# A change to a kernel

A Trainium2 kernel in raw Bass. Each change is traced through the code before it is run; then its result is given, and at the end why.

## The inputs

From the reference program:

~~~python
D_MODEL = 1024
BATCH = 1
SEQ = 1024
DEPTH = 2
DEC_BATCH = 8
DEC_SEQ = 4
PAST_LEN = 2048
PAGE_SIZE = 128
N_MIXERS = 4
GROUP_W = D_MODEL // N_MIXERS
HEAD_DIM = 64
N_HEADS = GROUP_W // HEAD_DIM
CONV_W = 3
DIL_PAIRS = ((128, 1), (512, 4), (2048, 16))
DIL_BLOCK = 128
MAX_WINDOW = 2048
DSA_TOPK = 256
DSA_QBLOCK = 128
IDX_HEADS = 4
IDX_DIM = 32
CHUNK = 128
GMLP_GROUPS = 4
ROPE_THETA = 500000.0
ROPE_FRAC = 4
D_FF = -(-8 * D_MODEL // (3 * 256)) * 256
EPS = 1e-6
SPLIT_SIZES = (GROUP_W,) * 9 + (IDX_HEADS * IDX_DIM, IDX_DIM, IDX_HEADS) + (GROUP_W,) * 2
PROJ_COLS = sum(SPLIT_SIZES)
ATTN_SCALE = HEAD_DIM ** -0.5
kernel_name = "hymba_conv_dilated_dsa_gmlp_step"
_drawn_inputs = setup_inputs
def setup_inputs(seed: int = 0) -> dict:
    key = jax.random.key(seed)
    ks = jax.random.split(key, 24)
    n_pages = PAST_LEN // PAGE_SIZE
    n_pool = (5 * DEC_BATCH * n_pages) // 4
    wb = min(MAX_WINDOW, PAST_LEN)
    def nrm(k, shape, s=1.0):
        return s * jax.random.normal(k, shape, jnp.float32)
    perm = jax.random.permutation(ks[8], n_pool)
    page_table = perm[:DEC_BATCH * n_pages].reshape(DEC_BATCH, n_pages).astype(jnp.int32)
    return {
        "x_prompt": nrm(ks[0], (BATCH, SEQ, D_MODEL)),
        "x_sample": nrm(ks[1], (DEC_BATCH, DEC_SEQ, D_MODEL)),
        "cache_conv_a": nrm(ks[2], (DEPTH, DEC_BATCH, CONV_W - 1, GROUP_W)),
        "cache_k_b": nrm(ks[3], (DEPTH, DEC_BATCH, wb, N_HEADS, HEAD_DIM)),
        "cache_v_b": nrm(ks[4], (DEPTH, DEC_BATCH, wb, N_HEADS, HEAD_DIM)),
        "cache_k_c": nrm(ks[5], (DEPTH, n_pool, PAGE_SIZE, N_HEADS, HEAD_DIM)),
        "cache_v_c": nrm(ks[6], (DEPTH, n_pool, PAGE_SIZE, N_HEADS, HEAD_DIM)),
        "cache_kidx_c": nrm(ks[7], (DEPTH, n_pool, PAGE_SIZE, IDX_DIM)),
        "page_table": page_table,
        "w_in": nrm(ks[9], (DEPTH, D_MODEL, PROJ_COLS), D_MODEL ** -0.5),
        "conv_w_a": nrm(ks[10], (DEPTH, CONV_W, GROUP_W), 0.5),
        "ln_g_d": 1.0 + nrm(ks[11], (DEPTH, GROUP_W), 0.05),
        "ln_b_d": nrm(ks[12], (DEPTH, GROUP_W), 0.02),
        "w_s_d": nrm(ks[13], (DEPTH, GMLP_GROUPS, CHUNK, CHUNK), CHUNK ** -0.5),
        "b_s_d": 1.0 + nrm(ks[14], (DEPTH, GMLP_GROUPS, CHUNK), 0.1),
        "w_o": nrm(ks[15], (DEPTH, D_MODEL, D_MODEL), D_MODEL ** -0.5),
        "w_gate": nrm(ks[16], (DEPTH, D_MODEL, D_FF), D_MODEL ** -0.5),
        "w_up": nrm(ks[17], (DEPTH, D_MODEL, D_FF), D_MODEL ** -0.5),
        "w_down": nrm(ks[18], (DEPTH, D_FF, D_MODEL), D_FF ** -0.5),
        "g_pre_mix": 1.0 + nrm(ks[19], (DEPTH, D_MODEL), 0.05),
        "g_post_mix": 1.0 + nrm(ks[20], (DEPTH, D_MODEL), 0.05),
        "g_pre_ffn": 1.0 + nrm(ks[21], (DEPTH, D_MODEL), 0.05),
        "g_post_ffn": 1.0 + nrm(ks[22], (DEPTH, D_MODEL), 0.05),
    }
def setup_inputs(seed=0):
    import zlib
    import numpy as np
    out = dict(_drawn_inputs(seed))
    spreads = {}
    factors = {'ln_b_d': 2.872}
    for name, (base, spread) in spreads.items():
        noise = np.random.default_rng([zlib.crc32(name.encode()), seed]).standard_normal(out[name].shape)
        drawn = base * np.exp(spread * noise) if base else spread * noise
        out[name] = __import__('jax').numpy.asarray(drawn.astype(out[name].dtype))
    for name, factor in factors.items():
        out[name] = (out[name] * factor).astype(out[name].dtype)
    return out
~~~

## The kernel

This version passes the check below. Parts that the changes do not touch are left out, as marked.

~~~python
from contextlib import ExitStack, contextmanager
import numpy as np
import concourse.bass as bass
from concourse import mybir
ALU = mybir.AluOpType
ACT = mybir.ActivationFunctionType
AX = mybir.AxisListType
F32 = mybir.dt.float32
BF16 = mybir.dt.bfloat16
I32 = mybir.dt.int32
F32R = mybir.dt.float32r
P = 128
D = 1024
DEPTH = 2
SEQ = 1024
DB, DT = 8, 4
PAST = 2048
PAGE = 128
PAGES = PAST // PAGE
POOL_PAGES = 5 * DB * PAGES // 4
GW = 256
# ... lines 22 to 32 left out
KC = D // P
FC = FF // P
NS = DB * DT
TILES = SEQ // P + 1
PT = SEQ // P
T = SEQ + NS
TH = T // 3
NBANK = 8
C_AH, C_AB, C_AC, C_BQ, C_BK, C_BV, C_CQ, C_CK, C_CV = (i * GW for i in range(9))
C_IX = 9 * GW
IXW = IXH * IXD + IXD + IXH
C_DU = C_IX + IXW
C_DV = C_DU + GW
# ... lines 46 to 50 left out
BLOCKS = [[(C_IX, IXW)], [(C_CV, GW)], [(C_CQ, GW)], [(C_CK, GW)], [(C_DV, GW)], [(C_AH, P), (C_AC, P)], [(C_AH + P, P), (C_AC + P, P)],
          [(C_BQ, GW)], [(C_BK, GW)], [(C_BV, GW)], [(C_AB, GW)], [(C_DU, GW)]]
KIN = PAST // 512 * DB * P
PAGES_AT = 170720
EARLY_END = PAGES_AT + 4 * (KIN + 2 * KC * GW + P + NS + P + NS + 4 * len(SLOTS))
SBUF_END = 229344
def tok(n):
    return P if n < PT else NS
def cols(n):
    return slice(n * P, n * P + tok(n))
# ... lines 61 to 105 left out
    for name, half in (("rope_h", HD // 8), ("rope_i", IXD // 8)):
# ... lines 107 to 117 left out
def program(nc, io):
    nc.disable_value_cache = True
    with ExitStack() as es:
        es.enter_context(small(nc))
        c = Shared()
        c.nc, c.io, c.tag = nc, io, ""
        def sb(name, shape, dt=F32, stack=es):
            return stack.enter_context(nc.sbuf_tensor(name + c.tag, shape, dt))
        def sem(name):
            s = es.enter_context(nc.semaphore(name))
            return s
        @contextmanager
        def phase():
            with ExitStack() as st:
                c.phase_sems = []
                c.layer_sem = lambda name: c.phase_sems.append(st.enter_context(nc.semaphore(name + c.tag))) or c.phase_sems[-1]
# ... lines 134 to 139 left out
        c.sb = sb
        c.ps = es.enter_context(nc.psum_tensor("ps", [P, NBANK, 512], F32))
        c.xpark = nc.dram_tensor("xpark", (P, KC * T), F32, kind="Internal").ap()
        c.ident = sb("ident", [P, P])
# ... lines 144 to 148 left out
        c.xT = sb("xT", [P, KC, T])
# ... lines 150 to 154 left out
        early_buffers(c, sem)
        with phase() as st:
            load_x(c, st)
        for layer in range(DEPTH):
            c.l, c.tag = layer, f"_{layer}"
            with ExitStack() as st_mix:
                mixer_buffers(c, st_mix)
                with ExitStack() as st_in:
                    c.sb("early_place", [P, (EARLY_END - PAGES_AT) // 4 - KIN], stack=st_in)
                    with phase() as st:
                        mix_in(c, st)
                with phase() as st:
# ... lines 167 to 174 stand in the diff
    at = lambda p_: slice(PIECES[p_][0] * P, min(PIECES[p_][1] * P, T))
    wide = lambda p_: at(p_).stop - at(p_).start
    xt = nc.alloc_sbuf_tensor_at("x_tok", [P, TILES, D], F32, offset=c.m_at)
    W_SQ = 4
    sb = lambda n, shape, dt=F32: c.sb(n, shape, dt, stack=st)
    sb("x_tok_place", [P, 1024])
    page_step, places, tables = sb("page_step", [P, 1]), sb("places", [1, DB * PAGES]), sb("tables", [1, DB * PAGES], I32)
    g, sq, rstd = sb("first_g", [P, KC]), sb("first_sq", [P, W_SQ, 3 * P]), sb("first_rstd", [P, 2, 3 * P])
    assert nc.sbuf_base <= PAGES_AT
    s = lambda n: c.layer_sem(f"x_{n}")
    x_in = [s(f"in{n}") for n in range(TILES)]
    ident_in, table_in, g_in, rope_in, ones_set, placed, spread, rows_set, turned, kept_dve, kept_act, squared, summed, rooted, inverted, h_done, parked = (
# ... lines 187 to 189 left out
    with nc.Block() as block:
        @block.sync
        def _(sp):
            sp.dma_start(tables[:, :], io["page_table"].rearrange("b p -> (b p)").rearrange("(o n) -> o n", o=1)).then_inc(table_in, 16)
            sp.dma_start(page_step[:, :], io["page_step"]).then_inc(table_in, 16)
            sp.dma_start(c.ident[:, :], io["ident"]).then_inc(ident_in, 16)
            for n in range(TILES):
                src = io["x_prompt"][0, n * P:n * P + P, :] if n < PT else io["x_sample"].rearrange("b t d -> (b t) d")
                sp.dma_start(xt[:tok(n), n, :], src).then_inc(x_in[n], 16)
            sp.dma_start(g[:, :], gain(io["g_pre_mix"], 0)).then_inc(g_in, 16)
            load_columns(c, sp, 0, 0)
            load_columns(c, sp, 1, 0)
            load_index_constants(c, sp)
            sp.dma_start(c.rope_h[:, :, :], io["rope_h"].rearrange("p (n w) -> p n w", n=TILES)).then_inc(rope_in, 16)
            sp.dma_start(c.rope_i[:, :, :], io["rope_i"].rearrange("p (n w) -> p n w", n=TILES)).then_inc(rope_in, 16)
            for p_, (_, end) in enumerate(PIECES):
                sp.wait_ge(kept_dve, end)
                sp.wait_ge(kept_act, end)
                sp.dma_start(c.xpark.rearrange("p (k t) -> p k t", k=KC)[:, :, at(p_)], xT[:, :, at(p_)]).then_inc(parked, 16)
            sp.wait_ge(rope_in, 32)
            sp.wait_ge(parked, 48)
        @block.gpsimd
        def _(pool):
            pool.memset(c.ones[:, :], 1.0).then_inc(ones_set, 1)
            pool.memset(c.eps[:, :], EPS).then_inc(ones_set, 1)
            pool.wait_ge(rows_set, 4)
            for i in range(DB * PAGES // 4):
                gather_index_page(c, pool, i, c.page_rows)
        @block.tensor
        def _(pe):
            def turn(*tiles):
                for n in tiles:
                    m = tok(n)
                    pe.wait_ge(x_in[n], 16)
                    for half in range(2):
                        i = 2 * n + half
                        if i >= NB_TURN:
                            j = i - NB_TURN
                            pe.wait_ge(kept_act if j % 2 else kept_dve, j // 2 + 1)
# ... lines 229 to 231 left out
                        ins.then_inc(turned, 1)
# ... lines 233 to 240 left out
            pe.matmul(ps[:, 7, 0:DB * PAGES], c.ones[0:1, :], places[:, :], start=True, stop=True).then_inc(spread, 1)
# ... lines 242 to 249 left out
        def _(act):
            def keep(*tiles):
                for n in tiles:
                    act.wait_ge(turned, 2 * n + 2)
                    act.activation(xT[:, 4:8, cols(n)], ps[:, (2 * n + 1) % NB_TURN, :].rearrange("p (k t) -> p k t", k=4)[:, :, 0:tok(n)],
                                   ACT.Copy).then_inc(kept_act, 1)
            def square(p_):
                act.wait_ge(kept_dve, PIECES[p_][1])
                act.wait_ge(kept_act, PIECES[p_][1])
                for k in range(KC):
                    if KC * p_ + k >= W_SQ:
                        act.wait_ge(summed, KC * p_ + k - W_SQ + 1)
                    act.activation(sq[:, k % W_SQ, 0:wide(p_)], xT[:, k, at(p_)], ACT.Square).then_inc(squared, 1)
            def root(p_):
                act.wait_ge(summed, KC * p_ + KC)
                if p_ == 2:
                    act.wait_ge(h_done, KC)
                act.activation(rstd[:, p_ % 2, 0:wide(p_)], ps[:, 6, 0:wide(p_)], ACT.Sqrt, bias=c.eps[:, 0:1], scale=1.0 / D).then_inc(rooted, 1)
            act.wait_ge(ones_set, 2)
            keep(0, 1, 2, 3)
            square(0)
            root(0)
            keep(4, 5, 6)
            square(1)
            root(1)
            keep(7, 8)
            square(2)
            root(2)
        @block.vector
        def _(dve):
            def keep(*tiles):
                for n in tiles:
                    dve.wait_ge(turned, 2 * n + 1)
                    dve.tensor_copy(xT[:, 0:4, cols(n)], ps[:, 2 * n % NB_TURN, :].rearrange("p (k t) -> p k t", k=4)[:, :, 0:tok(n)]).then_inc(kept_dve, 1)
            def first_h(p_):
                r = rstd[:, p_ % 2, 0:wide(p_)]
                dve.wait_ge(rooted, p_ + 1)
                dve.reciprocal(r, r).then_inc(inverted, 1)
                dve.wait_ge(inverted, p_ + 1)
                dve.wait_ge(g_in, 16)
                for k in range(KC):
                    dve.scalar_tensor_tensor(out=hT[:, k, at(p_)], in0=xT[:, k, at(p_)], scalar=g[:, k:k + 1], in1=r,
                                             op0=ALU.mult, op1=ALU.mult).then_inc(h_done, 1)
            dve.wait_ge(table_in, 32)
            dve.tensor_copy(places[:, :], tables[:, :]).then_inc(placed, 1)
            dve.wait_ge(spread, 1)
            for q in range(4):
                rows = slice(32 * q, 32 * q + 32)
                dve.tensor_scalar(c.page_rows[rows, :], ps[rows, 7, 0:DB * PAGES].rearrange("p (e q) -> p e q", q=4)[:, :, q],
                                  float(PAGE // 4), page_step[rows, 0:1], ALU.mult, ALU.add).then_inc(rows_set, 1)
            dve.wait_ge(rows_set, 4)
            dve.tensor_scalar(c.rows_next[:, :], c.page_rows[:, :], (DEPTH - 1) * POOL_PAGES * PAGE // 4, None, ALU.add)
            keep(0, 1, 2, 3, 4)
            first_h(0)
            keep(5, 6, 7)
# ... lines 305 to 361 stand in the diff
    def sb(name, shape, dt=F32):
        return c.sb(name, shape, dt, stack=st)
    c.kT = {"b": c.xT[:, 0:2, :], "c": c.xT[:, 2:4, :]}
    c.qiT = c.xT[:, 4, :]
    c.kiT = c.xT[:, 5, :]
    c.acT = c.xT[:, 6:8, :]
    c.v = {"b": sb("v_b", [P, TILES, GW]), "c": sb("v_c", [P, TILES, GW])}
    c.chunk = {"b": 2, "c": 4}
    c.wi = sb("wi", [P, TILES, IXH])
# ... lines 371 to 377 left out
def early_buffers(c, sem):
    at = [PAGES_AT]
    def place(name, shape):
        t = c.nc.alloc_sbuf_tensor_at(name, shape, F32, offset=at[0])
        at[0] += 4 * int(np.prod(shape[1:]))
        return t
# ... lines 384 to 389 left out
    c.w_in = [sem(f"w_in{i}") for i in range(2)]
    c.ki_sem, c.const_in = [sem(f"ki_in{ch}") for ch in range(PAST // 512)], sem("ix_const_in")
    c.early_sems = [*c.w_in, *c.ki_sem, c.const_in]
    c.wo_raw = c.nc.alloc_sbuf_tensor_at("wo_raw", [P, KC, D], F32, offset=c.m_at + 8 * KC * T + 4 * KC * D)
    c.wo_in = [sem(f"wo_in{k}") for k in range(KC)]
def load_columns(c, sp, g, l):
    w_all, o = c.io["w_in"][l].rearrange("(k p) n -> p k n", p=P), 0
    for a, w in BLOCKS[g]:
        sp.dma_start(c.W[:, g % 2, :, o:o + w], w_all[:, :, a:a + w]).then_inc(c.w_in[g % 2], 16)
        o += w
def load_index_constants(c, sp):
    for dst, name in ((c.causal[:, :], "causal"), (c.rep_heads[:, :], "rep_heads"), (c.sum_heads[:, :], "sum_heads"), (c.new_ok[:, :], "new_ok"),
                      (c.bounds[:, :, :].rearrange("p q r -> p (q r)"), "count_bounds")):
        sp.dma_start(dst, c.io[name]).then_inc(c.const_in, 16)
def load_output_rows(c, sp, k):
    sp.dma_start(c.wo_raw[:, k, :], c.io["w_o"][c.l][k * P:(k + 1) * P, :]).then_inc(c.wo_in[k], 16)
def gather_index_page(c, pool, i, rows):
    page_keys = c.io["cache_kidx_c"].rearrange("l g (j c) d -> (l g j) (c d)", c=4)
    ch, b = i // DB, i % DB
    e = b * (PAST // 512) + ch
    pool.indirect_dma_start(c.ki_in[:, ch, b, :], None, page_keys,
                            bass.IndirectOffsetOnAxis(ap=rows[:, e:e + 1], axis=0)).then_inc(c.ki_sem[ch], 16)
def mask_at(n):
    return slice(P * n * (n + 1) // 2, P * (n + 1) * (n + 2) // 2)
def mix_in(c, st):
    nc, io, ps, hT, l = c.nc, c.io, c.ps, c.hT, c.l
    sb = lambda name, shape, dt=F32: c.sb(name, shape, dt, stack=st)
# ... lines 417 to 419 left out
    NSTAGE = 4
# ... lines 421 to 462 left out
    w_in, ki_sem, in_, late_in = c.w_in, c.ki_sem, c.const_in, s("late_in")
# ... lines 464 to 511 left out
    before = [max((j for j in range(i) if bank[j] == bank[i]), default=None) for i in range(NU)]
    of_dve = [g in (AB, DU) or g in (A0, A1) and n == 1 for g, n, _ in units]
    def wait_freed(eng, i):
        eng.wait_ge(freed_dve if of_dve[i] else freed_act, sum(of_dve[j] == of_dve[i] for j in range(i + 1)))
    def staged(r, e):
        return sum(units[roping[x]][0] in (IX, CK, BK) for x in range(r) if x % NSTAGE == e)
# ... lines 518 to 523 left out
    with nc.Block() as block:
        @block.sync
        def _(sp):
            sp.dma_start(late_e[:, 1024:2048], io["own_col"]).then_inc(in_, 16)
            nv = 0
            for i, (g, n, _) in enumerate(units):
# ... lines 530 to 558 left out
                if i == first[BV]:
                    sp.wait_ge(ln_done, TILES)
                    sp.dma_start(io["s_v_d"][l].rearrange("b t n -> (b t) n"), c.vn[:NS, PT, :]).then_inc(v_out, 16)
# ... lines 562 to 567 left out
            for ch in range(HC):
                sp.wait_ge(ki_sem[ch], 16 * DB)
# ... lines 570 to 572 left out
        def _(pe):
            def project(i):
                g, n, th = units[i]
                if i == 0 or units[i - 1][0] != g:
                    pe.wait_ge(w_in[g % 2], loads[g])
# ... lines 578 to 610 left out
            def turn_queries():
# ... lines 612 to 615 left out
                pe.matmul(ps[:, 3, P:P + IXH], rep_heads[:, :], c.wi[:NS, PT, :], start=True, stop=True).then_inc(q["ixq_turned"], 1)
            def turn_pages(ch):
                if ch == 0:
                    pe.wait_ge(relud, IXH * len(chunks))
                else:
                    pe.wait_ge(q["s_relu"], ch)
                pe.wait_ge(ki_sem[ch], 16 * DB)
# ... lines 623 to 626 left out
            def sample_heads(ch):
                pe.wait_ge(q["ki_copied"], ch + 1)
# ... lines 629 to 634 left out
            def sample_sum(ch):
                pe.wait_ge(q["s_relu"], ch + 1)
                if ch:
                    pe.wait_ge(q["s_kept"], ch)
                w = 512 if ch < HC else NS
                pe.matmul(ps[:NS, 3, 0:w], sum_heads[:, :], R[:, 0:w], start=True, stop=True).then_inc(q["s_sum"], 1)
            def new_heads():
                pe.wait_ge(q["s_relu"], HC)
                pe.matmul(ps[:, 4, 0:NS], ixf[0:32, :], c.kiT[0:32, SEQ:T], start=True, stop=True).then_inc(q["s_heads"], 1)
# ... lines 644 to 712 left out
        def _(act):
            def unload(i):
                g, n, th = units[i]
                act.wait_ge(proj_done, i + 1)
                if g in ROWS:
                    m = tok(n)
                    src = ps[:m, bank[i], :]
                    if i in rope_at:
# ... lines 721 to 726 left out
                        dst = stage[:m, r % NSTAGE, 0:w]
                    else:
                        w = GW
                        dst = c.vn[:m, n, :] if g == DV else c.v["c" if g == CV else "b"][:m, n, :]
# ... lines 731 to 756 left out
            def unturn(r):
# ... lines 758 to 760 left out
                dst = c.mT[:, c.chunk[x]:c.chunk[x] + 2, cols(n)] if g in (CQ, BQ) else c.kT[x][:, :, cols(n)]
# ... lines 762 to 809 left out
        def _(pool):
            pool.wait_ge(ln_inv, 1)
            pool.wait_ge(late_in, NLATE)
            for n in range(TILES):
                m = tok(n)
                pool.tensor_scalar(c.vn[:m, n, :], c.vn[:m, n, :], mv[:m, n, 0:1], ln_r[:m, n:n + 1],
                                   ALU.subtract, ALU.mult).then_inc(ln_1, 1)
            for n in range(TILES):
                m = tok(n)
                pool.wait_ge(ln_1, n + 1)
                pool.tensor_tensor(c.vn[:m, n, :], c.vn[:m, n, :], ln_g[:m], ALU.mult).then_inc(ln_2, 1)
            for n in range(TILES):
                m = tok(n)
                pool.wait_ge(ln_2, n + 1)
                pool.tensor_tensor(c.vn[:m, n, :], c.vn[:m, n, :], ln_b[:m], ALU.add).then_inc(ln_done, 1)
            for j, x in enumerate(MASKED):
                pool.wait_ge(q["sel"], j + 1)
                pool.tensor_tensor(score[x], score[x], junk[x], ALU.add).then_inc(q["united"], 1)
            for ch in range(HC):
                pool.wait_ge(ki_sem[ch], 16 * DB)
            pool.dma_reset(range(ki_sem[0].num, ki_sem[-1].num + 1))
        @block.vector
        def _(dve):
# ... lines 833 to 838 left out
            def rotate(i):
# ... lines 840 to 844 left out
                half = rot // 2
# ... lines 846 to 1093 left out
def attend(c, st):
    nc, io, ps, l = c.nc, c.io, c.ps, c.l
    sb = lambda name, shape, dt=F32: c.sb(name, shape, dt, stack=st)
# ... lines 1097 to 1114 left out
    in_, scored, biased, maxed, exped, turned, unloaded, rep_done, valued, inv_kept, out_done = (
# ... lines 1116 to 1125 left out
    QB = 4
# ... lines 1127 to 1137 left out
    NSLOT = len(slots)
# ... lines 1139 to 1142 left out
    NQ = NK // QB
# ... lines 1144 to 1150 left out
    pages = {n: io[f"cache_{n}_c"].rearrange("l g (j c) h d -> (l g j) (c h d)", c=4) for n in "kv"}
    win = {n: io[f"cache_{n}_b"][l].rearrange("b s h d -> b s (h d)") for n in "kv"}
    def loads_of(i):
        _, x, ci, a, nt, b = items[i]
        dst = slots[i % NSLOT].rearrange("p (t n) -> p t n", t=4)
# ... lines 1156 to 1161 left out
        before = [j for j in range(i % NSLOT, i + 1, NSLOT)]
# ... lines 1163 to 1176 left out
    def half(i, hf):
# ... lines 1178 to 1188 left out
    halves = [(Q, hf, j) for Q in range(NQ) for hf in range(2) for j in range(0, QB, 2)]
# ... lines 1190 to 1207 left out
    for _, todo in waiting:
# ... lines 1209 to 1247 left out
    with nc.Block() as block:
        @block.sync
        def _(sp):
            for dst, name in ((rep_rows[:, :], "rep_rows"), (bias_sb[:, :], "bias_sb"),
                              (half_head[:, :, :].rearrange("p u n -> p (u n)"), "half_head"), (row_tok[:, :], "row_tok")):
                sp.dma_start(dst, io[name]).then_inc(q["const"], 16)
            sp.dma_start(bias_b[:, :], io["bias_b"]).then_inc(in_, 16)
            for i in range(2 * NK):
                if items[i][1] == "b":
                    wait_slot(sp, i)
                    for dst, src in loads_of(i):
                        sp.dma_start(dst, src).then_inc(by_sp[i % NSLOT], 16)
            sp.wait_ge(q["out"], 2)
            for k in range(2):
                load_output_rows(c, sp, k)
        @block.gpsimd
        def _(pool):
            for i in range(2 * NK):
                which, x, ci, _, _, b = items[i]
                if x == "c":
                    e = b * len(chunks["c"]) + ci
                    wait_slot(pool, i)
                    pool.indirect_dma_start(slots[i % NSLOT], None, pages[which],
                                            bass.IndirectOffsetOnAxis(ap=c.page_rows[:, e:e + 1], axis=0)).then_inc(by_pool[i % NSLOT], 16)
            for i in range(NSLOT):
                pool.wait_ge(by_pool[i], 16 * sum(items[j][1] == "c" for j in range(i, 2 * NK, NSLOT)))
            assert [x.num for x in by_pool] == list(range(by_pool[0].num, by_pool[0].num + NSLOT))
            pool.dma_reset(range(by_pool[0].num, by_pool[0].num + NSLOT))
        @block.tensor
        def _(pe):
# ... lines 1278 to 1286 left out
            def turn(b):
# ... lines 1288 to 1293 left out
                ins.then_inc(turned, 1)
            def values(j):
# ... lines 1296 to 1305 left out
                pe.transpose(ps[:, O_BANK, P:2 * P], rep[:, j % 2, :, :].rearrange("p h d -> p (h d)"), c.ident[:, :]).then_inc(valued, 1)
            def turn_keys(i, hf):
# ... lines 1308 to 1318 left out
                ins.then_inc(q["turned"], 1)
# ... lines 1320 to 1426 left out
        def _(act):
# ... lines 1428 to 1435 left out
            def unload(b):
                j, hh, a, nb = batches[b]
                act.wait_ge(turned, b + 1)
                if j:
                    act.wait_ge(valued, j)
                act.activation(PTs[:, hh, a:a + nb, :].rearrange("p b t -> p (b t)"), ps[:, 2 + b % 2, 0:nb * P], ACT.Copy).then_inc(unloaded, 1)
            def copy_keys(i, hf):
                Q, idx, dst, src = keys_of(i, hf)
                act.wait_ge(q["turned"], idx + 1)
                if Q:
                    act.wait_ge(q["qk"], scores_done(Q - 1, hf))
                act.activation(dst, src, ACT.Copy).then_inc(q["copied_act"], 1)
# ... lines 1448 to 1450 left out
            def copy_probs(g):
                if g % 2:
                    return
                dst, src = probs_of(g)
# ... lines 1455 to 1457 left out
                act.activation(dst, src, ACT.Copy).then_inc(q["p_act"], 1)
            def keep_inverse(j):
# ... lines 1460 to 1462 left out
                act.activation(inv_cols[:, j % 2, :], ps[:, O_BANK, P:2 * P], ACT.Copy).then_inc(inv_kept, 1)
# ... lines 1464 to 1478 left out
        def _(dve):
            spills = [0]
            def bias_scores(i):
# ... lines 1482 to 1487 left out
                if a == 0 and j >= 2:
                    dve.wait_ge(turned, batches_of[j - 2][-1] + 1)
# ... lines 1490 to 1504 left out
            def out(j):
                x, n, p = jobs[j]
                dve.wait_ge(inv_kept, j + 1)
                dve.tensor_tensor(c.mT[:, c.chunk[x] + p, cols(n)], ps[:, O_BANK, 0:P], inv_cols[:, j % 2, :], ALU.mult).then_inc(out_done, 1)
            def copy_keys(i, hf):
                Q, idx, dst, src = keys_of(i + 1, hf)
                dve.wait_ge(q["turned"], idx + 1)
                if Q:
                    dve.wait_ge(q["qk"], scores_done(Q - 1, hf))
                dve.tensor_copy(dst, src).then_inc(q["copied_dve"], 1)
# ... lines 1515 to 1534 left out
            def copy_probs(g):
                if g % 2 == 0:
                    return
                dst, src = probs_of(g)
# ... lines 1539 to 1541 left out
                dve.tensor_copy(dst, src).then_inc(q["p_dve"], 1)
# ... lines 1543 to 1601 left out
            for i in range(NSLOT):
                dve.wait_ge(by_pool[i], 16 * sum(items[j][1] == "c" for j in range(i, 2 * NK, NSLOT)))
# ... lines 1604 to 1608 left out
    if k > 1:
        pool.wait_ge(added, k - 1)
    pool.tensor_tensor(acc[:, :], acc[:, :], sq[:, k % 2, :], ALU.add).then_inc(added, 1)
def channel(c, st):
# ... lines 1613 to 1618 stand in the diff
        assert at + 4 * int(np.prod(shape[1:])) <= SBUF_END
        return nc.alloc_sbuf_tensor_at(name + c.tag, shape, dt, offset=at)
    rest = c.m_at + 4 * KC * T
    act_hi, act_lo = c.act_hi, place("act_lo", rest, [P, KC, T], F32R)
    over = rest + 4 * KC * T
    wo_hi, wo_raw, wo_lo = place("wo_hi", over, [P, KC, D], F32R), c.wo_raw, place("wo_lo", over + 4 * KC * D, [P, KC, D], F32R)
    at_scr = over + 8 * KC * D
    y_even, y_even2 = place("y_even", c.m_at + 24576, [P, 6, TH]), place("y_even2", at_scr, [P, 2, TH])
    y_odd = place("y_odd", c.m_at + 13312, [P, KC, TH])
# ... lines 1628 to 1632 left out
    w_hi = [place(f"w_hi{s_}", a, [P, KC, P], F32R) for s_, a in enumerate(at_slot)]
    w_raw = [place(f"w_raw{s_}", a + 4096, [P, KC, P]) for s_, a in enumerate(at_slot)]
    w_lo = [place(f"w_lo{s_}", a + 4096, [P, KC, P], F32R) for s_, a in enumerate(at_slot)]
    sg = place("silu", c.m_at + 24576, [P, 2, T])
    at_tile = [over + 4 * T * i + (0 if i < 3 else PAGES_AT - over - 12 * T) for i in range(16)]
    at_tile = at_tile[:3] + at_tile[7:] + at_tile[3:7]
    a_hi = [place(f"a_hi{i}", at_tile[2 * i], [P, T], F32R) for i in range(KC)]
    a_lo = [place(f"a_lo{i}", at_tile[2 * i + 1], [P, T], F32R) for i in range(KC)]
    a_raw = place("a_raw", over + 12 * T, [P, 2, TH])
# ... lines 1642 to 1647 stand in the diff
    blocks = []
    for p_, fs in enumerate(parts):
        for i, f in enumerate(fs):
            blocks += [("gate", p_, i, wg[:, :, f * P:(f + 1) * P]), ("up", p_, i, wu[:, :, f * P:(f + 1) * P])]
        if p_ + 1 < len(parts):
            blocks += [("down", p_, d, wd[:, fs[0]:fs[-1] + 1, d * P:(d + 1) * P]) for d in range(KC)]
    NB = len(blocks)
# ... lines 1655 to 1665 left out
    down_end = [max(j for j in range(NB) if blocks[j][:2] == ("down", p_)) for p_ in range(len(parts) - 1)]
    s = lambda n: c.layer_sem(f"ch_{n}")
    x_in, x1_in, w_in = ([s(f"{n}{i}") for i in range(m)] for n, m in (("x_in", 3), ("x1_in", 3), ("w_in", 6)))
    wo_in = c.wo_in
    c.phase_sems.extend(wo_in)
    g_in, parked, x2_parked = s("g_in"), s("parked"), s("x2_parked")
    wo_hi_done, wo_lo_done, m_hi, m_lo, m_mm, m_sq, y_kept, m_add, m_sum, m_root, m_inv, scaled, x_done, x_sq, x_add, h_raw, h_hi, h_lo = (
        s(n) for n in ("wo_hi", "wo_lo", "m_hi", "m_lo", "m_mm", "m_sq", "y_kept", "m_add", "m_sum", "m_root", "m_inv", "scaled", "x_done",
                       "x_sq", "x_add", "h_raw", "h_hi", "h_lo"))
    w_hi_done, w_lo_done, mm, sg_done, mul, a_hi_done, a_lo_done, dn = (s(n) for n in ("w_hi", "w_lo", "mm", "silu", "mul", "a_hi", "a_lo", "down"))
# ... lines 1676 to 1681 stand in the diff
        def _(sp):
            def load(j):
                sp.dma_start(w_raw[slot(j)][:, 0:sources[j].shape[1], :], sources[j]).then_inc(w_in[slot(j)], 16)
            for k in range(2, KC):
# ... lines 1686 to 1692 stand in the diff
            for th in range(2):
                sp.wait_ge(x_done, KC * (th + 1))
                sp.dma_start(third(xpark, th), third(xT, th)).then_inc(parked, 16)
# ... lines 1696 to 1700 left out
            sp.dma_start(third(xpark, 2), third(xT, 2)).then_inc(parked, 16)
            for j in range(3, NB + NL):
                sp.wait_ge(mm, fin[min(j - 3, NB - 1)])
                load(j)
# ... lines 1705 to 1716 stand in the diff
            sp.wait_ge(x2_parked, 48)
        @block.tensor
        def _(pe):
            def terms(b, hi, lo, x_hi, x_lo, first, end):
                for i, (w, x) in enumerate(((hi, x_hi), (hi, x_lo), (lo, x_hi))):
                    ins = pe.matmul(bank(b), w, x, start=first and i == 0, stop=end and i == 2)
                return ins
            def add_up(rows, b, sem):
                pe.matmul(bank(b), c.ones[:, :], rows, start=True, stop=True).then_inc(sem, 1)
# ... lines 1726 to 1784 left out
            def sum_y(th):
                pe.wait_ge(d_add, (KC - 1) * (th + 1))
                pe.wait_ge(y_done, KC)
                pe.wait_ge(d_root, th)
                add_up(acc2[:, :], 6, d_sum)
            def take_y(d):
                if d == 0:
                    pe.wait_ge(d_root, 2)
                pe.wait_ge(d_sq, 2 * KC + d + 1)
                pe.matmul(bank(6), c.ones[:, :], sq2[:, d % 2, :] if d else acc2[:, :], start=d == 0, stop=d == KC - 1).then_inc(d_taken, 1)
            def take_x(th, *ks):
                for k in ks:
                    if k == 0:
                        pe.wait_ge(y_done, KC)
                        pe.wait_ge(x2_root, th)
                    pe.wait_ge(x2_sq, KC * th + k + 1)
# ... lines 1801 to 1806 stand in the diff
                for d in range(KC):
                    if k == 0:
                        n = max(x for x in range(len(seq)) if x % 8 == d)
# ... lines 1810 to 1813 left out
            for th in (1, 2):
                for d in range(KC):
                    n = KC * (th - 1) + d
                    pe.wait_ge(y_done, n + 1 if n < 6 else KC + n - 5)
                    for k in range(NL):
                        if d == 0:
                            pe.wait_ge(a_lo_done, 3 * last[k] + th + 1)
                        ins = down(d, k, th)
# ... lines 1822 to 1835 stand in the diff
                        take_x(1, 2, 3)
                    if (th, d) == (2, 5):
                        take_x(1, 4, 5)
                        take_y(0)
                    if (th, d) == (2, 6):
# ... lines 1841 to 1849 stand in the diff
                act.activation(act_hi[:, k, of(th)], mT[:, k, of(th)], ACT.Copy).then_inc(m_hi, 1)
            def keep(th, d):
                act.wait_ge(m_mm, KC * th + d + 1)
                if d == 0 and th:
# ... lines 1854 to 1861 left out
                act.activation(y(th, d), bank(d), ACT.Copy).then_inc(y_kept, 1)
            def root(r):
# ... lines 1864 to 1866 left out
                act.activation(rstd[:, :], bank(7), ACT.Sqrt, bias=c.eps[:, 0:1], scale=1.0 / D).then_inc(m_root, 1)
            def square_x(th, *ks):
                for k in ks:
                    act.wait_ge(x_done, KC * th + k + 1)
                    act.activation(y(th, k), xT[:, k, of(th)], ACT.Square).then_inc(x_sq, 1)
            def split_h(th, *ks):
                for k in ks:
                    act.wait_ge(h_raw, KC * th + k + 1)
                    act.activation(act_hi[:, k, of(th)], y(th, k), ACT.Copy).then_inc(h_hi, 1)
            def split_w(j):
                K = sources[j].shape[1]
                act.wait_ge(w_in[slot(j)], 16 * (loads_before(j) + 1))
                act.activation(w_hi[slot(j)][:, 0:K, :], w_raw[slot(j)][:, 0:K, :], ACT.Copy).then_inc(w_hi_done, 1)
            for k in range(KC):
                act.wait_ge(wo_in[k], 16)
                act.activation(wo_hi[:, k, :], wo_raw[:, k, :], ACT.Copy).then_inc(wo_hi_done, 1)
# ... lines 1883 to 1940 left out
            def square_y(th, *ds):
                for d in ds:
                    act.wait_ge(y_done, KC * th + d + 1)
                    if d == 0 and th:
                        act.wait_ge(d_sum, th)
                    if th == 2 and d >= 3:
                        act.wait_ge(d_taken, d - 1)
                    elif d >= 3:
                        act.wait_ge(d_add, (KC - 1) * th + d - 2)
                    act.activation(sq2[:, d % 2, :] if d else acc2[:, :], xT[:, d, of(th)], ACT.Square).then_inc(d_sq, 1)
            def root_y(th):
                if th < 2:
                    act.wait_ge(d_sum, th + 1)
                else:
                    act.wait_ge(d_taken, KC)
                act.activation(rstd1[:, :], bank(6), ACT.Sqrt, bias=c.eps[:, 0:1], scale=1.0 / D).then_inc(d_root, 1)
            def root_x(th):
                act.wait_ge(x2_sum, th + 1)
                if th:
                    act.wait_ge(h_done, KC * th)
                act.activation(rstd2[:, :], bank(7), ACT.Sqrt, bias=c.eps[:, 0:1], scale=1.0 / D).then_inc(x2_root, 1)
            def square_x2(th, *ks):
# ... lines 1963 to 1970 stand in the diff
            square_x2(0, 3, 4)
            square_y(1, 5)
            square_x2(0, 5, 6, 7)
            square_y(1, 6)
            root_x(0)
            square_y(1, 7)
            root_y(1)
            square_y(2, 0)
# ... lines 1979 to 1991 left out
        def _(pool):
# ... lines 1993 to 2028 left out
            rest_of_w(1)
            rest_of_w(2)
            add_x(2, *range(1, KC))
# ... lines 2032 to 2044 stand in the diff
                    if d > 1:
                        pool.wait_ge(d_add, (KC - 1) * th + d - 1)
                    pool.tensor_tensor(acc2[:, :], acc2[:, :], sq2[:, d % 2, :], ALU.add).then_inc(d_add, 1)
            add_y2(0, *range(1, KC))
            add_y2(1, *range(1, KC))
        @block.vector
        def _(dve):
# ... lines 2052 to 2060 left out
            for th in range(3):
                invert(2 * th + 1)
                dve.wait_ge(x_in[th], 16)
                for k in range(KC + 1):
# ... lines 2065 to 2067 left out
                    if k:
                        dve.wait_ge(scaled, KC * th + k)
                        dve.tensor_tensor(xT[:, k - 1, of(th)], xT[:, k - 1, of(th)], y(th, k - 1), ALU.add).then_inc(x_done, 1)
# ... lines 2071 to 2079 left out
            for n, (j, th) in enumerate(seq):
# ... lines 2081 to 2095 left out
                elif p_ == 0:
                    if i == 0 and th == 0:
                        dve.wait_ge(parked, 48)
                    dve.tensor_copy(xT[:, i, of(th)], bank(n % 8)).then_inc(dn, 1)
                else:
                    dve.tensor_tensor(xT[:, i, of(th)], bank(n % 8), xT[:, i, of(th)], ALU.add).then_inc(dn, 1)
            def finish(th, *ds):
                for d in ds:
                    dve.wait_ge(d_mm, KC * th + d + 1)
                    dve.tensor_tensor(xT[:, d, of(th)], bank(down_bank(th, d)), xT[:, d, of(th)], ALU.add).then_inc(y_done, 1)
            def invert_1(th):
                dve.wait_ge(d_root, th + 1)
                dve.reciprocal(rstd1[:, :], rstd1[:, :]).then_inc(d_inv, 1)
                dve.wait_ge(d_inv, th + 1)
                dve.wait_ge(x1_in[th], 16)
# ... lines 2111 to 2114 left out
            def new_x(th, *ks):
                for k in ks:
                    dve.scalar_tensor_tensor(out=xT[:, k, of(th)], in0=xT[:, k, of(th)], scalar=gains[:, 2, k:k + 1], in1=rstd1[:, :],
                                             op0=ALU.mult, op1=ALU.mult).then_inc(scaled2, 1)
                    dve.wait_ge(scaled2, KC * th + k + 1)
                    dve.tensor_tensor(xT[:, k, of(th)], xT[:, k, of(th)], hT[:, k, of(th)], ALU.add).then_inc(x2_done, 1)
            def next_h(th, *ks):
                for k in ks:
                    dve.scalar_tensor_tensor(out=hT[:, k, of(th)], in0=xT[:, k, of(th)], scalar=gains[:, 3, k:k + 1], in1=rstd2[:, :],
                                             op0=ALU.mult, op1=ALU.mult).then_inc(h_done, 1)
            finish(0, *range(KC))
            finish(1, 0, 1)
            invert_1(0)
            finish(1, 2, 3)
            new_x(0, 0, 1, 2)
            finish(1, 4)
            new_x(0, 3, 4)
# ... lines 2132 to 2137 stand in the diff
            new_x(1, 0, 1)
            finish(2, 1)
            new_x(1, 2, 3)
            finish(2, 2)
            new_x(1, 4, 5, 6, 7)
            finish(2, 3, 4)
            next_h(0, *range(KC))
            finish(2, 5)
# ... lines 2146 to 2163 left out
def build(nc, shapes):
    io = {n: nc.dram_tensor(f"in_{n}", sh, dt, kind="ExternalInput").ap() for n, (sh, dt) in shapes.items()}
    for n, sh in _OUTS:
        io[n] = nc.dram_tensor(f"out_{n}", sh, F32, kind="ExternalOutput").ap()
# ... lines 2168 to 2177 left out
~~~

## The check

Each version is built for the chip and then run in the instruction-level simulator with its race detector on. The run must end, and the outputs must be finite and agree with the reference within bounds. A version can fail by a data race, a semaphore race, a deadlock, NaN or inf, wrong values, a read of memory that it has not written, or a refusal by the build. The simulator fills memory that was never written with NaN and refuses most reads of bytes that still belong to an earlier tile.

## Change 1, to the kernel above

~~~diff
--- before.py
+++ after.py
@@ -167,8 +167,6 @@
                     attend(c, st)
             with phase() as st:
                 channel(c, st)
-        with ExitStack() as st:
-            store_y(c, sem, st)
 def load_x(c, st):
     nc, io, ps, xT, hT = c.nc, c.io, c.ps, c.xT, c.hT
     PIECES = ((0, 3), (3, 6), (6, TILES))
@@ -305,57 +303,6 @@
             first_h(1)
             keep(8)
             first_h(2)
-def store_y(c, sem, st):
-    nc, io = c.nc, c.io
-    xT = c.xT
-    NY = 4
-    yt = c.sb("y_tok", [P, NY, D], stack=st)
-    turned, kept_dve, kept_act = sem("y_turned"), sem("y_kept_dve"), sem("y_kept_act")
-    y_out = [sem(f"y_out{i}") for i in range(NY)]
-    ps = c.ps
-    with nc.Block() as block:
-        @block.sync
-        def _(sp):
-            for n in range(TILES):
-                m = tok(n)
-                sp.wait_ge(kept_dve, n + 1)
-                sp.wait_ge(kept_act, n + 1)
-                dst = io["y_prompt"][0, n * P:n * P + m, :] if n < PT else io["y_sample"].rearrange("b t d -> (b t) d")
-                sp.dma_start(dst, yt[:m, n % NY, :]).then_inc(y_out[n % NY], 16)
-            for i in range(NY):
-                sp.wait_ge(y_out[i], 16 * len(range(i, TILES, NY)))
-            for g in range(2):
-                sp.wait_ge(c.w_in[g], 16 * len(BLOCKS[g]))
-            sp.wait_ge(c.const_in, 80)
-            for ch in range(PAST // 512):
-                sp.wait_ge(c.ki_sem[ch], 16 * DB)
-        @block.tensor
-        def _(pe):
-            for n in range(TILES):
-                m = tok(n)
-                for half in range(2):
-                    if n >= NY:
-                        pe.wait_ge(kept_act if half else kept_dve, n - NY + 1)
-                    for q in range(4):
-                        k = 4 * half + q
-                        ins = pe.transpose(ps[:m, (2 * n + half) % NBANK, q * P:(q + 1) * P], xT[:, k, cols(n)], c.ident[:, :])
-                    ins.then_inc(turned, 1)
-        @block.scalar
-        def _(act):
-            for n in range(TILES):
-                m = tok(n)
-                if n >= NY:
-                    act.wait_ge(y_out[n % NY], 16 * (n // NY))
-                act.wait_ge(turned, 2 * n + 2)
-                act.activation(yt[:m, n % NY, 512:1024], ps[:m, (2 * n + 1) % NBANK, :], ACT.Copy).then_inc(kept_act, 1)
-        @block.vector
-        def _(dve):
-            for n in range(TILES):
-                m = tok(n)
-                if n >= NY:
-                    dve.wait_ge(y_out[n % NY], 16 * (n // NY))
-                dve.wait_ge(turned, 2 * n + 1)
-                dve.tensor_copy(yt[:m, n % NY, 0:512], ps[:m, 2 * n % NBANK, :]).then_inc(kept_dve, 1)
 def gain(io_g, l):
     return io_g[l].rearrange("(k p) -> p k", p=P)
 def mixer_buffers(c, st):
@@ -1613,6 +1560,7 @@
     nc, io, ps, l, xT, mT, hT = c.nc, c.io, c.ps, c.l, c.xT, c.mT, c.hT
     xpark = c.xpark.rearrange("p (k t) -> p k t", k=KC)
     of = lambda th: slice(th * TH, (th + 1) * TH)
+    final = l == DEPTH - 1
     third = lambda a, th: a[:, :, of(th)]
     bank = lambda b: ps[:, b, 0:TH]
     def place(name, at, shape, dt=F32):
@@ -1642,6 +1590,15 @@
     assert over + 12 * T + 8 * TH <= PAGES_AT and max(at_tile) + 4 * T <= at_scr + 24 * TH + 128
     sq2, acc2, rstd1, rstd2 = (place(n, c.m_at + 24576 + 4 * TH * i, [P, w, TH] if w > 1 else [P, TH])
                                for n, i, w in (("down_sq", 0, 2), ("down_acc", 2, 1), ("down_rstd1", 3, 1), ("down_rstd2", 4, 1)))
+    NYT, EARLY_Y = 8, 10
+    yt = place("y_tok", PAGES_AT, [P, NYT, 512])
+    assert 2048 * NYT <= 16 * T
+    y_halves = [(n, half) for n in range(5) for half in range(2)] + [(n, half) for half in range(2) for n in range(5, TILES)]
+    NYH = len(y_halves)
+    y_ready = [KC * ((n * P + tok(n) - 1) // TH) + 4 * half + 4 for n, half in y_halves]
+    y_bank = lambda i: 7 if i < EARLY_Y else (0, 1, 2, 3, 4, 5, 7, 6)[i - EARLY_Y]
+    y_by_dve = [i >= EARLY_Y + 4 and i % 2 == 0 for i in range(NYH)]
+    y_nth = [sum(y_by_dve[x] == y_by_dve[i] for x in range(i + 1)) for i in range(NYH)]
     PART = KC
     parts = [list(range(a, min(a + PART, FC))) for a in range(0, FC, PART)]
     wg, wu, wd = (io[n][l].rearrange("(k p) n -> p k n", p=P) for n in ("w_gate", "w_up", "w_down"))
@@ -1676,6 +1633,8 @@
     d_mm, y_done, d_sq, d_add, d_taken, d_sum, d_root, d_inv, scaled2, x2_done, x2_sq, x2_sum, x2_root, x2_inv, h_done = (
         s(n) for n in ("d_mm", "y_done", "d_sq", "d_add", "d_taken", "d_sum", "d_root", "d_inv", "scaled2", "x2_done", "x2_sq", "x2_sum", "x2_root",
                        "x2_inv", "h_done"))
+    y_turned, y_kept_act, y_kept_dve = s("y_turned"), s("y_kept_act"), s("y_kept_dve")
+    y_out = [s(f"y_out{i}") for i in range(NYT)]
     down_bank = lambda th, d: d if th == 0 else (KC * (th - 1) + d) % 6
     with nc.Block() as block:
         @block.sync
@@ -1686,7 +1645,7 @@
                 load_output_rows(c, sp, k)
             for th in range(3):
                 sp.dma_start(third(xT, th), third(xpark, th)).then_inc(x_in[th], 16)
-            for i, g in enumerate((gain(io["g_post_mix"], l), gain(io["g_pre_ffn"], l), gain(io["g_post_ffn"], l), gain(io["g_pre_mix"], DEPTH - 1))):
+            for i, g in enumerate((gain(io["g_post_mix"], l), gain(io["g_pre_ffn"], l), gain(io["g_post_ffn"], l), gain(io["g_pre_mix"], min(l + 1, DEPTH - 1)))):
                 sp.dma_start(gains[:, i, :], g).then_inc(g_in, 16)
             sp.wait_ge(m_lo, 3 * KC)
             load(0)
@@ -1705,12 +1664,21 @@
             sp.wait_ge(parked, 48)
             for th in range(3):
                 sp.dma_start(third(hT, th), third(xpark, th)).then_inc(x1_in[th], 16)
+            if final:
+                for i, (n, half) in enumerate(y_halves):
+                    m, w = tok(n), slice(512 * half, 512 * half + 512)
+                    sp.wait_ge(y_kept_dve if y_by_dve[i] else y_kept_act, y_nth[i])
+                    dst = io["y_prompt"][0, n * P:n * P + m, w] if n < PT else io["y_sample"].rearrange("b t d -> (b t) d")[:, w]
+                    sp.dma_start(dst, yt[:m, i % NYT, :]).then_inc(y_out[i % NYT], 16)
+                for i in range(NYT):
+                    sp.wait_ge(y_out[i], 16 * len(range(i, NYH, NYT)))
+                return
             for th in range(2):
                 sp.wait_ge(x2_done, KC * (th + 1))
                 sp.dma_start(third(xpark, th), third(xT, th)).then_inc(x2_parked, 16)
             sp.wait_ge(d_mm, 3 * KC)
-            load_columns(c, sp, 0, DEPTH - 1)
-            load_columns(c, sp, 1, DEPTH - 1)
+            load_columns(c, sp, 0, l + 1)
+            load_columns(c, sp, 1, l + 1)
             load_index_constants(c, sp)
             sp.wait_ge(x2_done, 3 * KC)
             sp.dma_start(third(xpark, 2), third(xT, 2)).then_inc(x2_parked, 16)
@@ -1801,6 +1769,19 @@
                     ins = pe.matmul(bank(7), c.ones[:, :], hT[:, k, of(th)], start=k == 0, stop=k == KC - 1)
                     if k == KC - 1:
                         ins.then_inc(x2_sum, 1)
+            def turn_y(*halves):
+                for i in halves:
+                    n, half = y_halves[i]
+                    m = tok(n)
+                    pe.wait_ge(x2_done, y_ready[i])
+                    pe.wait_ge(y_done, KC if i < EARLY_Y else 3 * KC)
+                    if y_bank(i) == 7 and i:
+                        pe.wait_ge(y_kept_act, min(i, EARLY_Y))
+                    if y_bank(i) == 6:
+                        pe.wait_ge(d_root, 3)
+                    for q in range(4):
+                        ins = pe.transpose(ps[:m, y_bank(i), q * P:(q + 1) * P], xT[:, 4 * half + q, cols(n)], c.ident[:, :])
+                    ins.then_inc(y_turned, 1)
             for k in range(NL):
                 pe.wait_ge(w_lo_done, NB + k + 1)
                 pe.wait_ge(a_lo_done, 3 * last[k] + 1)
@@ -1822,14 +1803,22 @@
                     ins.then_inc(d_mm, 1)
                     if (th, d) == (1, 1):
                         sum_y(0)
+                    if (th, d) == (2, 0):
+                        sum_y(1)
+                    if final:
+                        if (th, d) == (1, 7):
+                            turn_y(0)
+                        if th == 2:
+                            if d >= 2:
+                                take_y(d - 2)
+                            turn_y(d + 1)
+                        continue
                     if (th, d) == (1, 4):
                         take_x(0, 0, 1)
                     if (th, d) == (1, 5):
                         take_x(0, 2, 3, 4)
                     if (th, d) == (1, 6):
                         take_x(0, 5, 6, 7)
-                    if (th, d) == (2, 0):
-                        sum_y(1)
                     if (th, d) == (2, 3):
                         take_x(1, 0, 1)
                     if (th, d) == (2, 4):
@@ -1841,9 +1830,12 @@
                         take_x(1, 6, 7)
                         for e in range(1, 5):
                             take_y(e)
-            for e in range(5, KC):
+            for e in range(KC - 2 if final else 5, KC):
                 take_y(e)
-            take_x(2, *range(KC))
+            if final:
+                turn_y(*range(KC + 1, NYH))
+            else:
+                take_x(2, *range(KC))
         @block.scalar
         def _(act):
             def split_m(th, k):
@@ -1963,8 +1955,26 @@
                 for k in ks:
                     act.wait_ge(x2_done, KC * th + k + 1)
                     act.activation(hT[:, k, of(th)], xT[:, k, of(th)], ACT.Square).then_inc(x2_sq, 1)
+            def keep_y(*halves):
+                for i in halves:
+                    m = tok(y_halves[i][0])
+                    if i >= NYT:
+                        act.wait_ge(y_out[i % NYT], 16 * (i // NYT))
+                    act.wait_ge(y_turned, i + 1)
+                    act.activation(yt[:m, i % NYT, :], ps[:m, y_bank(i), :], ACT.Copy).then_inc(y_kept_act, 1)
             square_y(0, *range(KC))
             root_y(0)
+            if final:
+                square_y(1, *range(KC))
+                keep_y(0)
+                root_y(1)
+                for d in range(KC - 1):
+                    square_y(2, d)
+                    keep_y(d + 1)
+                square_y(2, KC - 1)
+                root_y(2)
+                keep_y(*(i for i in range(KC, NYH) if not y_by_dve[i]))
+                return
             square_y(1, 0, 1, 2, 3)
             square_x2(0, 0, 1, 2)
             square_y(1, 4)
@@ -2032,13 +2042,13 @@
             pages = 0
             for j in range(3, NB + NL):
                 rest_of_w(j)
-                if j > down_end[-1] + 1 and pages < DB * PAGES // 4:
+                if not final and j > down_end[-1] + 1 and pages < DB * PAGES // 4:
                     if pages == 0:
                         pool.wait_ge(mm, fin[down_end[-1]])
                     for _ in range(4):
                         gather_index_page(c, pool, pages, c.rows_next)
                         pages += 1
-            assert pages == DB * PAGES // 4
+            assert final or pages == DB * PAGES // 4
             def add_y2(th, *ds):
                 for d in ds:
                     pool.wait_ge(d_sq, KC * th + d + 1)
@@ -2132,6 +2142,26 @@
             finish(1, 5)
             new_x(0, 5, 6, 7)
             finish(1, 6, 7)
+            if final:
+                finish(2, 0)
+                invert_1(1)
+                new_x(1, 0, 1)
+                finish(2, 1)
+                new_x(1, 2, 3)
+                finish(2, 2)
+                new_x(1, 4, 5)
+                finish(2, 3)
+                new_x(1, 6, 7)
+                finish(2, 4, 5, 6, 7)
+                invert_1(2)
+                new_x(2, *range(KC))
+                for i in range(NYH):
+                    if y_by_dve[i]:
+                        m = tok(y_halves[i][0])
+                        dve.wait_ge(y_out[i % NYT], 16 * (i // NYT))
+                        dve.wait_ge(y_turned, i + 1)
+                        dve.tensor_copy(yt[:m, i % NYT, :], ps[:m, y_bank(i), :]).then_inc(y_kept_dve, 1)
+                return
             invert_2(0)
             finish(2, 0)
             invert_1(1)
~~~

### Trace

1. The hunks, in order.
 - `program`: the `store_y` call and its body go (its buffer `y_tok`, semaphores `y_turned`, `y_kept_*`, `y_out0..3`, and closing waits on `c.w_in`, `c.const_in`, `c.ki_sem`).
 - `channel`: `final`, then `yt` of 8 slots of 512 fp32 at `PAGES_AT`, with `y_halves`, `y_ready`, `y_bank`, `y_by_dve`, `y_nth`.
 - Semaphores: `y_turned`, `y_kept_act`, `y_kept_dve`, eight `y_out`.
 - sync: gain index; a final branch with stores and a return; `load_columns` with `l + 1`.
 - tensor: `turn_y`, `sum_y(1)` moved, `take_y` rearranged.
 - scalar: `keep_y` and a final order. pool: no page gathers when final. vector: a final order.

2. Table sizes. `y_halves` has 10 entries for n 0..4, then n 5..8 half 0 (i 10..13), then n 5..8 half 1 (i 14..17); NYH = 18. TH = 1056/3 = 352. `y_ready`: n=0: 127//352=0, so 4, 8; n=1 (255) 4, 8; n=2 (383) third 1: 12, 16; n=3 (511) 12, 16; n=4 (639) 12, 16. For n=5 (767): 2, so 20/24; n=8: (1055)//352=2, 20/24. `x2_done` rises in order th then k, so 20 means third 2 with k 0..3, the chunks that half 0 reads. `y_bank`: 7 for i<10, then i=10..17 on 0,1,2,3,4,5,7,6. `y_by_dve`: i=14, 16. `y_nth` for ACT: i=0..13 gives 1..14, i=15 gives 15, i=17 gives 16; DVE: 1, 2.

3. Space for `yt`: 2048*8 = 16384 bytes and 16*T = 16896, so the assert holds. It overlays `at_tile` entries from PAGES_AT: for i>=3 the address is over+4T*i+PAGES_AT-over-12T = PAGES_AT+4T(i-3). So `yt` covers four tile slots, original i = 3..6. After the reorder these are the last four of the list, positions 12..15, which are a_hi6, a_lo6, a_hi7, a_lo7. Are those still read when `yt` is first written? FF = ceil(8192/768)*256 = 11*256 = 2816, FC = 22, parts of 8, 8, 6. The final part has NL = 6 entries (as `range(NL)` with down(d,k,th) suggests), so entries 6 and 7 are read by the middle part's down products only. Those precede the last down. `keep_y(0)` follows `y_turned` 1, which follows the whole of `(1, 7)` on the PE queue, and matmuls complete in program order, as the Trainium skill's TensorE page says. The writers of tiles 6 and 7 (a_hi, a_lo) were waited on by those matmuls. The weight slots w_* live at `at_slot`, a left-out line; `yt` sits inside four of the `at_tile` tiles, whose users are the ones just named. The early buffers begin at PAGES_AT too: `ki_in` is loaded with pages for the next layer only when not final; in layer 1 its readers ended before `channel`. Was `yt` ever shared with a prefetch in final? Pool and sync skip it. The tiles 6 and 7 having no other late use rests on the printed list.

4. Removed waits. `store_y` waited `c.w_in`, `c.const_in`, `c.ki_sem`: those were for the last prefetch into the next layer. In the old code the prefetch went out in every layer, (DEPTH-1), including the last, so those waits drained it. Now in the final layer no load is issued, and layer 1's `mix_in` waits `w_in[g % 2]` and `ki_sem` for its own. Pool's `dma_reset` there also follows. Old counts like 16*len(BLOCKS[g]) are consistent with one leftover prefetch after clearing. Closed.

5. `gains[:, 3]` for l = 1: index min(2, 1) = 1; same as before. For l = 0: 1. `load_columns` l + 1 = 1 for layer 0. No change of value.

6. `rows_next`, `hT`. With `final`, nothing writes hT after x1 arrives: `square_x2` and `next_h` do not run. `new_x` reads hT after `x1_in[th]` waits in `invert_1`. Sync loads hT after `parked` 48. Fine.

7. The tensor queue in the final layer. `(1,1)`: sum_y(0): needs d_add 7, y_done 8, then bank 6. `(1,7)`: `turn_y(0)`: waits x2_done 4, y_done 8, bank 7 with i=0 so no kept wait. Who used bank 7 last? For th 0, `down_bank(0, d)` = d, so d=7 sits in bank 7; `finish(0)` reads it, y_done 8 covers it. For th 1, 2 the banks are mod 6, so 0..5. Bank 7 is free. Bank 6 likewise: th 0's d=6, read by finish, y_done 8 in sum_y.
 th 2: d=0: sum_y(1) then `turn_y(1)`; d=1: turn_y(2); d=2: take_y(0), turn_y(3); ... d=7: take_y(5), turn_y(8). Then take_y(6), take_y(7). Then `turn_y(9..17)`. So turn_y(1..8) occur within th 2.

8. Does the DVE order feed these without a cycle? DVE: finish(0, all), finish(1,0,1), invert_1(0) (needs d_root 1), finish(1,2,3), new_x(0,0..2), finish(1,4), new_x(0,3,4), finish(1,5), new_x(0,5..7), finish(1,6,7), finish(2,0), invert_1(1), new_x(1,...)...
 - turn_y(0) at (1,7) wants x2_done 4: DVE needs d_mm up to 14 (finish(1,5), before new_x(0,5..)); k=3 comes after finish(1,4). x2_done 4 needs only d_mm 13. Fine.
 - The matmul for (2,0) waits n = 8, y_done: n>=6 so KC+n-5 = 11, i.e. finish(1,2). (2,1): 12; (2,7) n=15: 18, finish(2,1).
 - turn_y(1) after (2,0): x2_done 8; after finish(1,5): d_mm 14; available. y_kept_act 1: ACT's keep_y(0).
 - sum_y(1) after (2,0): d_add 14, y_done 8, d_root 1. d_add 14 needs square_y(1, all), ACT, y_done 16, finish(1,7) with d_mm 16, done before (2,0).
 - turn_y(2) after (2,1): x2_done 4. kept 2.
 - turn_y(3) after (2,2): take_y(0) first: d_root 2, d_sq 17 (square_y(2,0)), y_done 17 (finish(2,0), d_mm 17). OK. x2_done 8.
 - turn_y(4) after (2,3): take_y(1): d_sq 18, y_done 18, finish(2,1), which DVE reaches after invert_1(1) and new_x(1,0,1). invert_1(1) needs d_root 2: ACT root_y(1) after d_sum 2. turn_y(4) is n=2, half 0, x2_done 12: third 1 k 0..3, after new_x(1,2,3), preceded by finish(2,1) with d_mm 18. Fine, PE has issued (2,3).
 - turn_y(5) after (2,4): x2_done 16. new_x(1,6,7) comes after finish(2,3): d_mm 20. (2,4) matmul done gives 21. Fine.
 - take_y(2) in (2,4): y_done 19.
 - (2,7): y_done 18.
 All reachable.

9. ACT order: square_y(1, all); keep_y(0); root_y(1); then square_y(2, d), keep_y(d+1) for d 0..6; square_y(2,7); root_y(2); keep_y(8..). 
 - keep_y(0) needs turn_y(0), at (1,7), needing nothing further from ACT except d_root 1. square_y(1,7) needs y_done 16, d_mm 16: (1,7) increments d_mm before turn_y(0). Good.
 - root_y(1) waits d_sum 2, after (2,0). PE: sum_y(1) waits d_sq via d_add only. Good.
 - square_y(2,0): y_done 17, d_sum 2; keep_y(1): turned 2, good. square_y(2,1): y_done 18. DVE finish(2,1) after new_x(1,0,1) after invert_1(1). keep_y(2): turned 3, after (2,1).
 - square_y(2,d) for d>=3 waits d_taken d-1: d=3 needs 2, take_y(1), issued at (2,3) after (2,3) matmuls. take_y(1) needs d_sq 18. PE before it: turn_y(3) at (2,2), waiting y_kept_act 3 = keep_y(2). ACT reached that before square_y(2,3). Good. At (2,3): turn_y(4) waits kept 4 = keep_y(3), after square_y(2,2): y_done 19, finish(2,2), d_mm 19. Good.
 - d=7: d_taken 6, take_y(5) at (2,7): needs d_sq 22, square_y(2,5). turn_y(7) at (2,6) waits kept 7 = keep_y(6), after square_y(2,5). Good. keep_y(7) needs turned 8 = turn_y(7). turn_y(8) at (2,7) waits kept 8 = keep_y(7), no conflict: ACT does keep_y(7) (d=6) before square_y(2,7). 
 - take_y(6) needs d_sq 23; take_y(7) d_sq 24; root_y(2) d_taken 8. turn_y(9) then waits kept 9 = keep_y(8), after root_y(2). Good.

10. A same-bank hazard: turn_y(0..9) in bank 7, single buffered, kept waits i before each. For i=16 (bank 7): min(16,10)=10, keep_y(9). i=10: bank 0, `y_done` 24 covers finish(2,*) on banks 0..5. Bank 6 (i=17) waits d_root 3, root_y(2) read. ACT and DVE reading: i=14 bank 4 by DVE, i=16 bank 7 by DVE. Distinct banks, so no collision. In final, take_y interleaves its bank 6 accumulation with transposes in bank 7 and matmuls elsewhere; `first_mm` clears only its own bank, per the Trainium skill's PSUM page.

11. xT reads against writes. turn_y(i) reads whole tiles: n=2 spans columns 256..383, thirds 0 and 1, ready 12 covers both (third 0 all done). No later write of those columns in the chunks that the half reads: finish(2) and new_x(2) write third 2 only, and new_x(1) past x2_done 12 writes k 4..7. ACT's square_y and DVE writes: new_x(th) overwrites xT after square_y read it, ordered through d_root as before.
 For n=4: 512..639, inside third 1. Good.
 sq2/acc2 reuse: square_y(2,0) writes acc2 after d_sum 2. square_y(2,1), (2,2) write sq2[1], sq2[0]: were Pool's reads of square_y(1,7), (1,6) done? d_sum 2 implies d_add 14. Good. Pool's add for th=0, 1 is unchanged.
 rstd1 reuse: root_y(1) writes rstd1 while new_x(0) reads? d_sum 2 needs d_add 14 → square_y(1,7) → y_done 16 → finish(1,6,7) after new_x(0,5..7) on DVE. Semaphore y_done increments on finish's completion; DVE queue is strict FIFO, and the new_x waits scaled2 for each k. Closed. root_y(2) writes rstd1 while new_x(1) reads: d_taken 8 needs square_y(2,7), y_done 24, finish(2,7) after new_x(1,6,7), scaled2 waited. Closed.

12. `yt` slots: keep_y(i>=8) waits y_out[i%8] 16*(i//8). i=8: 16; i=16: 32 by DVE. Sync stores in order, so store 0..7 precede; sync waits kept counts per engine: i=14 DVE 1, i=15 ACT 15. DVE i=14 waits y_out[6] 16 (store 6); i=16 waits y_out[0] 32 (store 8). No cycle. Final waits: 16*len(range(i,18,8)): slots 0, 1 get 3. Store 17 (slot 1) needs keep 17 waiting y_out[1] 32, store 9. Good.
 Pool's in-order y_out use: two DMAs on one semaphore are separated by the slot reuse wait.
 Sync blocks at `y_kept` while earlier stores run; it issues nothing else. DMA partitions m=32 for n=8, sources contiguous. Does sync, before the branch, depend on later work? It loads hT after `parked` 48, early.

13. The `return` in sync skips `sp.wait_ge(x2_parked, 48)`, with no x2_parked DMA issued; closed. The `return` in the scalar and vector functions skips the non-final remainder. The ends of those functions in left-out lines (1979 to 1991 and 2146 to 2163) cannot be checked, but a return drops only later work. `phase()` may clear its semaphores at exit; unused x2_* ones stay 0.
 Semaphore count: 11 more in `channel` against seven persistent ones removed. 256 exist; the channel phase's names: 3+3+6+8+3+18+8+15+11 = 75, plus early ones. Room remains.
 SBUF `yt` is placed once per layer with the `c.tag` name, at a fixed offset like its neighbours.

14. Operand legality: transposes are fp32 into fp32 PSUM, [P, m] in, out [m, 128]. `yt` is fp32, read by DMA. ACT reads PSUM. All legal. PE in `turn_y` uses `c.ident`, loaded in the first phase. The store of `yt` for `y_sample[..., w]` slices a rearranged AP to [32, 512]; legal.

15. The riskiest access is `yt` over tiles 6 and 7, closed by PE program order before `y_turned` and by the last part's six entries. Bank 7 sharing closes by `y_kept_act`; the ordering of ACT, PE and DVE has been followed without a cycle. The forecast is that the version passes, the residue being the unseen weight slot addresses and the unseen phase exit.

Verdict before the run: it passes the check (chance of passing: 82 in 100).

### Result

The version passed the check. It also gave the right result on a Trainium2 chip.

## Why change 1 passed

A near version deadlocked:

~~~text
DeadlockException: Deadlock detected!
simulate(): machine quiescent with 46 timeline(s) still parked — deadlock:
  core 0 I-23562: parked on SemWait { wait: SyncWait { sync_type: semaphore, id: 244, ant_name: Some("ch_y_kept_act_1"), wait_mode: sem_ge_imm, wait_value: Some(5), wait_reg: None }, receive_overhead_ns: 0 }
  core 0 I-29368: parked on SemWait { wait: SyncWait { sync_type: semaphore, id: 244, ant_name: Some("ch_y_kept_act_1"), wait_mode: sem_ge_imm, wait_value: Some(5), wait_reg: None }, receive_overhead_ns: 29 }
~~~

From that version to this one:

~~~diff
--- before.py
+++ after.py
@@ -1809,10 +1809,7 @@
                         if (th, d) == (1, 7):
                             turn_y(0)
-                        if (th, d) == (2, 5):
-                            take_y(0)
-                        if (th, d) == (2, 6):
-                            for e in range(1, 5):
-                                take_y(e)
                         if th == 2:
+                            if d >= 2:
+                                take_y(d - 2)
                             turn_y(d + 1)
                         continue
@@ -1834,5 +1831,5 @@
                         for e in range(1, 5):
                             take_y(e)
-            for e in range(5, KC):
+            for e in range(KC - 2 if final else 5, KC):
                 take_y(e)
             if final:
~~~

The riskiest place is bank 7, shared by the first ten transposed halves. `turn_y(i)` waits `y_kept_act` i, and the matching `keep_y` stands on the scalar queue behind `square_y(2, d)`. From d = 3 that square waits `d_taken` d - 1, which the tensor queue itself must supply.

The changed version keeps pace with `if d >= 2: take_y(d - 2)` before `turn_y(d + 1)`. At (2, 3), `take_y(1)` raises `d_taken` to 2, so `square_y(2, 3)` and `keep_y(4)` can run before `turn_y(5)` at (2, 4).

The near version issued `take_y(0)` at (2, 5) and `take_y(1)` to `take_y(4)` at (2, 6). Its `turn_y(5)`, at (2, 4), waits for `y_kept_act` 5, the increment of `keep_y(4)`. That sits behind `square_y(2, 3)`, which waits for `d_taken` 2, that is `take_y(1)`, queued behind `turn_y(5)`. This cycle follows from the code.

The message prints two waits on `ch_y_kept_act_1` for 5. Likely one is `turn_y(5)` and the other the sync store of half 4, whose `y_nth` is 5; the message does not name the engines.

The trace in hindsight. The forecast was right. Step 9 decided it: it ties `square_y(2, 3)` to `take_y(1)` "at (2,3)" and `turn_y(4)` to `keep_y(3)`. It walks d = 3 and 7 but not 4 to 6; these hold by the same count, `take_y(d - 2)` being issued at (2, d).

Step 8 first says "DVE needs d_mm up to 14"; the value is 13, from `finish(1, 4)`, as the same line then states. Step 3 says that tiles 6 and 7 are read by "the middle part's down products only"; the first part also has eight entries and its own down blocks, so it reads them too, but earlier, which leaves the conclusion standing. Step 12 speaks of "Pool's in-order y_out use"; the stores that raise `y_out` are issued by sync, with `sp.dma_start`.

Step 3 rests on the left-out `at_slot` addresses, and step 13 on the phase exit and the end of the functions. The simulator pass leaves no fault there that the check catches, and the separate chip run gave the right result.

To carry over. When transposes that reuse one bank are interleaved with an accumulation on the same tensor queue, check that each wait for the bank to be emptied does not depend, through the scalar queue's order, on an accumulation step issued later on that tensor queue.
